# A change to a kernel

A Trainium2 kernel in Tile. Each change is traced through the code before it is run; then its result is given, and at the end why.

## The inputs

From the reference program:

~~~python
D_MODEL = 1024
BATCH = 1
SEQ = 512
DEPTH = 1
N_MEM = 256
EPS = 1e-6
MLSTM_HEADS = 4
MLSTM_HEAD_DIM = D_MODEL // MLSTM_HEADS
MLSTM_DIM = MLSTM_HEADS * MLSTM_HEAD_DIM
MLSTM_CHUNK = 128
CONV_WIDTH = 4
SGU_GROUPS = 8
SGU_GROUP_DIM = D_MODEL // SGU_GROUPS
SGU_DIM = SGU_GROUPS * SGU_GROUP_DIM
SGU_CHUNK = 128
N_BRANCH = 2
IN_WIDTHS = (2 * MLSTM_DIM, MLSTM_DIM, MLSTM_DIM, MLSTM_HEADS, MLSTM_HEADS, SGU_DIM, SGU_DIM, N_BRANCH * D_MODEL)
IN_DIM = sum(IN_WIDTHS)
SPLIT_POINTS = tuple(int(s) for s in np.cumsum(IN_WIDTHS)[:-1])
XATTN_HEADS = 4
XATTN_HEAD_DIM = D_MODEL // XATTN_HEADS
XATTN_DIM = XATTN_HEADS * XATTN_HEAD_DIM
MOE_GROUPS = 4
EXPERTS_PER_GROUP = 8
N_EXPERTS = MOE_GROUPS * EXPERTS_PER_GROUP
MOE_TOPK = 2
EXPERT_FF = D_MODEL // 2
MOE_BLOCK = 128
kernel_name = 'hybrid_mlstm_sgu_xattn_hmoe'
~~~

The reference program's inputs, by name, type and shape:

~~~text
x: float32 [1, 512, 1024]
mem: float32 [1, 256, 1024]
norm_mix_g: float32 [1, 1024]
w_in: float32 [1, 1024, 8200]
b_gate: float32 [1, 2048]
b_if: float32 [1, 8]
conv_w: float32 [1, 4, 2048]
conv_b: float32 [1, 2048]
mh_norm_g: float32 [1, 1024]
sgu_norm_g: float32 [1, 1024]
w_s: float32 [1, 8, 128, 128]
b_s: float32 [1, 8, 128]
w_out: float32 [1, 1024, 1024]
norm_x_g: float32 [1, 1024]
norm_mem_g: float32 [1, 1024]
w_xq: float32 [1, 1024, 1024]
w_xkv: float32 [1, 1024, 2048]
w_xo: float32 [1, 1024, 1024]
norm_moe_g: float32 [1, 1024]
w_rg: float32 [1, 1024, 4]
b_rg: float32 [1, 4]
w_re: float32 [1, 1024, 32]
b_re: float32 [1, 32]
w1: float32 [1, 32, 1024, 512]
w3: float32 [1, 32, 1024, 512]
w2: float32 [1, 32, 512, 1024]
norm_f_g: float32 [1024]
~~~

## The kernel

This version passes the check below. Parts that the changes do not touch are left out, as marked.

~~~python
from collections import deque
from contextlib import ExitStack
import numpy as np
import concourse.bass as bass
import concourse.tile as tile
from concourse import mybir
from concourse._compat import with_exitstack
import concourse._compat as _compat
def _warn_once_fixed(msg, *args, **kwargs):
    pass
_compat.warn_once_per_call_stack = _warn_once_fixed
_compat.log.warn_once_per_call_stack = _warn_once_fixed
try:
    import concourse.bass as _b
    _b.log.warn_once_per_call_stack = _warn_once_fixed
except Exception:
    pass
F32 = mybir.dt.float32
F32R = mybir.dt.float32r
BF = mybir.dt.bfloat16
I32 = mybir.dt.int32
AF = mybir.ActivationFunctionType
OP = mybir.AluOpType
AX = mybir.AxisListType
P = 128
D = 1024
S = 512
T = S // P
NMEM = 256
TM = NMEM // P
H = 4
DH = 256
EPS = 1e-6
NE = 32
FF = 512
CAP = 64
BIG = 1e30
SLOT = 2048
NSLOT = 15
LATE = 1
NAMES = {}
@with_exitstack
def trunk(ctx: ExitStack, tc: tile.TileContext, a: dict, out: bass.AP, dbg=None):
    nc = tc.nc
    PE, DV, AC, PO = nc.tensor, nc.vector, nc.scalar, nc.gpsimd
    cst = ctx.enter_context(tc.tile_pool(name="cst", bufs=1))
    big = ctx.enter_context(tc.tile_pool(name="big", bufs=1))
    psp = ctx.enter_context(tc.tile_pool(name="psp", bufs=1, space=bass.MemoryType.PSUM))
    ctx.enter_context(tc.manual_schedule())
    def dump(name, ap):
        if dbg is not None and name in dbg:
            nc.sync.dma_start(dbg[name], ap)
    def view(pool, shape, dt, name, tag, bufs, width):
        free = shape[1:]
        NAMES.setdefault(tag, set()).add(name)
        n = int(np.prod(free))
        t = pool.tile([P, n], dt, name=name, tag=tag, bufs=bufs, padded_shape=[P, width])[0:shape[0]]
        if len(free) == 2:
            t = t.rearrange("p (a b) -> p a b", b=free[1])
        elif len(free) == 3:
            t = t.rearrange("p (a b c) -> p a b c", b=free[1], c=free[2])
        return t
    def slot(shape, dt=F32, name="m8"):
        return view(big, shape, dt, name, "m8", NSLOT, SLOT * (2 if dt == BF else 1))
    def k4(shape, dt=F32, name="k4"):
        return view(big, shape, dt, name, "k4", 6, 1028)
    def k2(shape, dt=F32, name="k2"):
        return view(big, shape, dt, name, "k2", 11, (S + 3) * (2 if dt == BF else 1))
    def sm(shape, dt=F32, name="sm"):
        return view(big, shape, dt, name, "sm", 24, 16)
    def md(shape, dt=F32, name="md"):
        return view(big, shape, dt, name, "md", 8, 128)
    def bank(shape, dt=F32, name="ps"):
        return view(psp, shape, dt, name, "ps", 8, 512)
    def rows(w, r0, n, c0, nc_):
        return w[r0:r0 + n, c0:c0 + nc_].rearrange("(k p) c -> p k c", p=P)
    w_in, w_out, w_xq, w_xkv, w_xo = (a[n][0] for n in ("w_in", "w_out", "w_xq", "w_xkv", "w_xo"))
    x_sb = cst.tile([P, T, D], F32, name="x_sb")
    xr = a["x"][0].rearrange("(t p) d -> p t d", p=P)
    def load_x(t):
        nc.sync.dma_start(x_sb[:, t], xr[:, t])
    load_x(0)
    def bcast(v, n, tl):
        nc.gpsimd.dma_start(tl, bass.AP(tensor=v.tensor, offset=v.offset, ap=[[0, P], [1, n]]))
    def gain(name, src, eng=None):
        g = k4([P, D], name=name)
        (eng or nc.gpsimd).dma_start(g, bass.AP(tensor=src.tensor, offset=src.offset, ap=[[0, P], [1, D]]))
        return g
    g_mix = gain("g_mix", a["norm_mix_g"], nc.scalar)
    ident = cst.tile([P, P], F32, name="ident")
    PO.memset(ident, 0.0)
    PO.affine_select(ident, ident, pattern=[[-1, P]], base=0, channel_multiplier=1,
                     compare_op=OP.not_equal, fill=1.0)
    mhalf = cst.tile([P, 16], F32, name="mhalf")
    PO.memset(mhalf, -0.5)
    class Stream:
        def __init__(self, items):
            self.items, self.raw, self.cut = items, {}, {}
        def load(self, i):
            if i < len(self.items) and i not in self.raw:
                w, r0, c0 = self.items[i]
                t = slot([P, 4, 512], name="raw")
                nc.sync.dma_start(t, rows(w, r0, 512, c0, 512))
                self.raw[i] = t
        def split(self, i):
            if i < len(self.items) and i not in self.cut:
                self.load(i)
                raw = self.raw[i]
                hi = slot([P, 4, 512], F32R, name="whi")
                lo = slot([P, 4, 512], F32R, name="wlo")
                for q in range(2):
                    s = slice(2 * q, 2 * q + 2)
                    AC.copy(hi[:, s], raw[:, s])
                    DV.tensor_sub(lo[:, s], raw[:, s], hi[:, s].bitcast(F32))
                self.cut[i] = (hi, lo)
        def at(self, i):
            self.split(i)
            return self.cut[i]
        def ahead(self, i):
            self.split(i + 1)
            self.load(i + 2)
            self.load(i + 3)
    Q0, V0, O0, I0, U0, SV0, G0 = 0, 2048, 3072, 4096, 4104, 5128, 6152
    order = []
    def blk(w, c0):
        order.extend([(w, 0, c0), (w, 512, c0)])
# ... lines 127 to 147 left out
    def nxt():
        r = ws.at(pos[0])
        pos[0] += 1
        return r
    def ahead():
        ws.ahead(pos[0] - 1)
    side = deque()
    def pump(n=1):
        while n > 0 and side:
            try:
                next(side[0])
                n -= 1
            except StopIteration:
                side.popleft()
    def drain():
        pump(10 ** 6)
    def rstd_of(ssq, n, width):
        m = sm([P, n], name="ms")
        DV.tensor_scalar(m, ssq, 1.0 / width, EPS, op0=OP.mult, op1=OP.add)
        r = sm([P, n], name="rs")
        PO.tensor_tensor(r, m, mhalf[:, :n], op=OP.pow)
        return r
    def norm_tok(src, g, dst):
        ssq = sm([P, 1], name="ssq")
        AC.activation(dst, src, AF.Square, accum_out=ssq)
        r = rstd_of(ssq, 1, D)
        DV.scalar_tensor_tensor(dst, src, r, g, op0=OP.mult, op1=OP.mult)
    def transposed(src, hi, lo, t):
        ps = bank([P, 4, P], name="pT")
        for k in range(4):
            PE.transpose(ps[:, k], src[:, k * P:(k + 1) * P], ident)
        ts = slice(t * P, (t + 1) * P)
        AC.copy(hi[:, :, ts], ps)
        DV.tensor_sub(lo[:, :, ts], ps, hi[:, :, ts].bitcast(F32))
    def xparts(n=S):
        return ([slot([P, 4, n], F32R, name=f"xh{i}") for i in range(2)],
                [slot([P, 4, n], F32R, name=f"xl{i}") for i in range(2)])
    def turn(xs, parts, t):
        for i in range(2):
            transposed(xs[:, i * 512:(i + 1) * 512], parts[0][i], parts[1][i], t)
    def norms(n, src, g, parts):
        xs = None
        for t in range(n + 1):
            new = None
            if t < n:
                new = k4([P, D], name="xs")
                norm_tok(src(t), g, new)
            if xs is not None:
                turn(xs, parts, t - 1)
            xs = new
            yield
    def three(ps, lh, ll, rh, rl, first, last):
        PE.matmul(ps, lh, rh, start=first, stop=False)
        PE.matmul(ps, ll, rh, start=False, stop=False)
        PE.matmul(ps, lh, rl, start=False, stop=last)
    def tok_unit(ps, parts, kh, w, t, first, last):
        hi, lo = w
        ts = slice(t * P, (t + 1) * P)
        for k in range(4):
            three(ps, parts[0][kh][:, k, ts], parts[1][kh][:, k, ts], hi[:, k], lo[:, k],
                  first and k == 0, last and k == 3)
    def block_tok(parts, evac, nt=T, pre=None, pumps=1):
        ps = {}
        for kh in range(2):
# ... lines 212 to 214 left out
            for t in range(nt):
                if kh == 0:
                    if pre:
                        pre(t)
                    ps[t] = bank([P, 512], name="acc")
                tok_unit(ps[t], parts, kh, w, t, kh == 0, kh == 1)
                if kh == 1:
                    evac(t, ps[t])
                if pre and t == 0:
                    ahead()
                pump(pumps)
    def block_T(parts, evac, pumps=1):
        ps = {}
        for kh in range(2):
            hi, lo = nxt()
            ahead()
            for m in range(4):
                if kh == 0:
                    ps[m] = bank([P, 512], name="acc")
                ms = slice(m * P, (m + 1) * P)
                for k in range(4):
                    first, last = kh == 0 and k == 0, kh == 1 and k == 3
                    xh, xl = parts[0][kh][:, k], parts[1][kh][:, k]
                    PE.matmul(ps[m], hi[:, k, ms], xh, start=first, stop=False)
                    PE.matmul(ps[m], hi[:, k, ms], xl, start=False, stop=False)
                    PE.matmul(ps[m], lo[:, k, ms], xh, start=False, stop=last)
                if kh == 1:
                    evac(m, ps[m])
# ... lines 243 to 250 left out
    def norm0(t):
        x0[t] = k4([P, D], name="xs")
        norm_tok(x_sb[:, t], g_mix, x0[t])
    norm0(0)
    ws.split(0)
    vrow = md([96, P], name="vrow")
    nc.scalar.dma_start(vrow[0:64], a["conv_w"][0].rearrange("j (c p) -> (j c) p", p=P))
    nc.scalar.dma_start(vrow[64:80], a["conv_b"][0].rearrange("(c p) -> c p", p=P))
    nc.scalar.dma_start(vrow[80:88], a["b_s"][0])
    nc.scalar.dma_start(vrow[88:96], a["norm_moe_g"][0].rearrange("(c p) -> c p", p=P))
    vec = cst.tile([P, 96], F32, name="vec")
    wif = cst.tile([P, 8, 8], F32, name="wif")
    nc.scalar.dma_start(wif, w_in[:, I0:I0 + 8].rearrange("(k p) c -> p k c", p=P))
    bif = cst.tile([64, 1], F32, name="bif")
    b_if = a["b_if"]
    nc.scalar.dma_start(bif[0:4], b_if[0, 0:4].rearrange("(h o) -> h o", o=1))
    nc.scalar.dma_start(bif[32:36], b_if[0, 4:8].rearrange("(h o) -> h o", o=1))
    maskbig = md([P, P], name="maskbig")
    PO.memset(maskbig, 0.0)
    PO.affine_select(maskbig, maskbig, pattern=[[1, P]], base=0, channel_multiplier=-1,
                     compare_op=OP.is_ge, fill=BIG)
    sel = k2([4, 4, P], name="sel")
    PO.memset(sel, 1.0)
    PO.affine_select(sel, sel, pattern=[[-1, 4], [0, P]], base=0, channel_multiplier=1,
                     compare_op=OP.is_equal, fill=0.0)
    ones_r = md([4, P], name="ones_r")
    PO.memset(ones_r, 1.0)
    def pre0(t):
        if t + 1 < T:
            norm0(t + 1)
        turn(x0[t], xn, t)
# ... lines 282 to 286 left out
    def v_block(hb):
        for hh in range(2):
            vt[2 * hb + hh] = k4([P, T, DH + 1], name="v")
            PO.memset(vt[2 * hb + hh][:, :, DH:DH + 1], 1.0)
        def evac(t, ps):
            for hh in range(2):
                AC.copy(vt[2 * hb + hh][:, t, 0:DH], ps[:, hh * DH:(hh + 1) * DH])
        block_tok(xn, evac, pre=pre0 if hb == 0 else None)
    def qk_block(hb, which):
        dst = slot([P, 4, S], name="qk")
        qk[which, hb] = dst
        def evac(m, ps):
            cb = which * 8 + hb * 4 + m
            xp = k2([P, S + 3], name="xp")
            PO.memset(xp[:, 0:3], 0.0)
            AC.copy(xp[:, 3:], ps)
            acc = k2([P, S], name="cacc")
            AC.activation(acc, ps, AF.Identity, bias=vec[:, 64 + cb:65 + cb],
                          scale=vec[:, 48 + cb:49 + cb])
            for j in (2, 1, 0):
                DV.scalar_tensor_tensor(acc, xp[:, j:j + S], vec[:, j * 16 + cb:j * 16 + cb + 1],
                                        acc, op0=OP.mult, op1=OP.add)
            AC.activation(dst[:, m], acc, AF.Silu)
        block_T(xn, evac)
    def if_block():
# ... lines 312 to 319 left out
        ps = bank([P, S], name="pif")
# ... lines 321 to 331 left out
        AC.activation(e, e, AF.Exp, scale=-1.0)
        AC.activation(e, e, AF.Ln, bias=1.0)
        DV.scalar_tensor_tensor(f, f, 0.0, e, op0=OP.min, op1=OP.subtract)
# ... lines 335 to 368 left out
        cols = cst.tile([P, 14, 4], F32, name="cols")
# ... lines 370 to 419 left out
    def o_block(hb):
        og[hb] = slot([P, T, 512], name="og")
        def evac(t, ps):
            AC.activation(og[hb][:, t], ps, AF.Sigmoid)
        block_tok(xn, evac)
    def gate_evac(c0, use):
        bg = k2([P, 512], name="bg")
        bcast(a["b_gate"][0, c0:c0 + 512], 512, bg)
        def evac(t, ps):
            z = k2([P, 512], name="gz")
            DV.tensor_tensor(z, ps, bg, op=OP.add)
            AC.activation(z, z, AF.Sigmoid)
            use(t, z)
        return evac
# ... lines 434 to 437 left out
        PO.affine_select(wsn, wsn, pattern=[[0, 8], [-1, P]], base=0, channel_multiplier=1,
                         compare_op=OP.is_ge, fill=0.0)
        sgw["t"] = slot([P, 8, P], name="wsT")
        for _ in range(4):
# ... lines 442 to 463 left out
        def use(t, z, hb=hb):
            DV.tensor_mul(og[hb][:, t], og[hb][:, t], z)
# ... lines 466 to 471 left out
    svq = cst.tile([P, 2, T], F32, name="svq")
    def sv_block(hb):
        sv[hb] = slot([P, T, 512], name="sv")
        def evac(t, ps):
            AC.activation(sv[hb][:, t], ps, AF.Gelu_apprx_tanh)
            sq = k2([P, 512], name="sq")
            AC.activation(sq, sv[hb][:, t], AF.Square, accum_out=svq[:, hb, t:t + 1])
        block_tok(xn, evac)
# ... lines 480 to 483 left out
    DV.tensor_add(svs, svq[:, 0], svq[:, 1])
    svr = rstd_of(svs, T, D)
    for hb in range(2):
        for t in range(T):
            DV.scalar_tensor_tensor(sv[hb][:, t], sv[hb][:, t], svr[:, t:t + 1],
                                    g_sgu[:, hb * 512:(hb + 1) * 512], op0=OP.mult, op1=OP.mult)
    ub = {}
    yT = None
    def u_block(hb):
        ub[hb] = slot([P, T, 512], name="ub")
        def evac(t, ps):
            AC.activation(ub[hb][:, t], ps, AF.Gelu_apprx_tanh)
        block_tok(xn, evac)
    def mix(hb):
        for gl in range(4):
            g = hb * 4 + gl
            gs = slice(gl * P, (gl + 1) * P)
            ps = bank([P, T, P], name="mixp")
            PE.matmul(ps, sgw["t"][:, g], sv[hb][:, :, gs], start=True, stop=True)
            DV.scalar_tensor_tensor(ub[hb][:, :, gs], ps, vec[:, 80 + g:81 + g], ub[hb][:, :, gs],
                                    op0=OP.add, op1=OP.mult)
            yield
    for hb in range(2):
        u_block(hb)
        side.append(mix(hb))
        def use(t, z, hb=hb):
            DV.tensor_mul(z, z, ub[hb][:, t])
            DV.tensor_add(ya[hb][:, t], ya[hb][:, t], z)
        block_tok(xn, gate_evac(D + hb * 512, use))
        drain()
    yT = xparts()
    def half_tok(parts, kh, c, pumps=1):
        w = nxt()
        ahead()
        for t in range(T):
            ps = bank([P, 512], name="acc")
            tok_unit(ps, parts, kh, w, t, True, True)
            xs = x_sb[:, t, c * 512:(c + 1) * 512]
            DV.tensor_add(xs, xs, ps)
            pump(pumps)
# ... lines 524 to 527 left out
    def side_y1():
        for t in range(T):
            transposed(ya[1][:, t], yT[0][1], yT[1][1], t)
            yield
# ... lines 532 to 534 left out
    def mem_src(t):
        return mem_sb[t]
    for t in range(TM):
        mem_sb[t] = k4([P, D], name="mem")
        nc.gpsimd.dma_start(mem_sb[t], a["mem"][0, t * P:(t + 1) * P])
    side.append(side_y1())
# ... lines 541 to 546 left out
    drain()
    dump("x1", x_sb)
    w1, w3, w2 = a["w1"][0], a["w3"][0], a["w2"][0]
    wt = {}
    def half_load(w, r0, nr, name):
        k = nr // P
        t = slot([P, k, 2048 // k], name=name)
        nc.sync.dma_start(t, w(r0, nr))
        return t
    def block_loads(tag, e):
        def of(w):
            if isinstance(e, int):
                return lambda r0, n: w[e, r0:r0 + n].rearrange("(k p) c -> p k c", p=P)
            return lambda r0, n: w[bass.ds(e, 1), r0:r0 + n].rearrange("o (k p) c -> p (o k) c", p=P)
        r = []
        for kh in range(2):
            for n, w in (("1", w1), ("3", w3)):
                r.append(((tag, n, kh), lambda w=w, kh=kh, n=n: half_load(of(w), kh * 512, 512, "we" + n)))
        for kh in range(2):
            r.append(((tag, "2", kh), lambda kh=kh: half_load(of(w2), kh * 256, 256, "we2")))
        return r
    todo = deque()
    for e in range(NE):
        todo.extend(block_loads(e, e))
    def moe_load(n):
        for _ in range(min(n, len(todo))):
            k, f = todo.popleft()
            wt[k] = f()
# ... lines 575 to 577 left out
    def later(f):
        yield
        f()
        yield
    side.append(norms(T, lambda t: x_sb[:, t], g_x, xq_in))
    for c in range(4):
        def evac(t, ps, c=c):
            if c >= 2:
                AC.copy(vm[:, t, (c - 2) * 512:(c - 1) * 512], ps)
                return
            kr = k2([P, 512], name="kr")
            AC.copy(kr, ps)
            def turn_k():
                pt = bank([P, 4, P], name="pT")
                for k in range(4):
                    PE.transpose(pt[:, k], kr[:, k * P:(k + 1) * P], ident)
                DV.tensor_copy(kt[:, 4 * c:4 * c + 4, t * P:(t + 1) * P], pt)
            side.append(later(turn_k))
# ... lines 596 to 599 left out
    def attn(hb):
        pTs, prs = {}, {}
        def score(hh, tp):
            h = 2 * hb + hh
            ps = bank([P, 2, NMEM], name="xs")
            for tt in range(2):
                t = 2 * tp + tt
                for c in range(2):
                    PE.matmul(ps[:, tt], qx[hb][:, 2 * hh + c, t * P:(t + 1) * P],
                              kt[:, 2 * h + c], start=c == 0, stop=c == 1)
            nm = sm([P, 2], name="nm")
            DV.tensor_reduce(nm, ps, axis=AX.X, op=OP.max, negate=True)
            DV.tensor_scalar(nm, nm, DH ** -0.5, None, op0=OP.mult)
            pr = k2([P, 2, NMEM], name="pr")
            sms = sm([P, 2], name="sms")
            for tt in range(2):
                AC.activation(pr[:, tt], ps[:, tt], AF.Exp, bias=nm[:, tt:tt + 1], scale=DH ** -0.5,
                              accum_out=sms[:, tt:tt + 1])
            rc = sm([P, 2], name="rcx")
            DV.reciprocal(rc, sms)
            for tt in range(2):
                DV.tensor_scalar(pr[:, tt], pr[:, tt], rc[:, tt:tt + 1], None, op0=OP.mult)
            prs[hh, tp] = pr
        def turn_p(hh, tp):
            if tp == 0:
                pTs[hh] = k4([P, TM, S], name="pT_sb")
            pr = prs[hh, tp]
            pt = bank([P, TM, 2, P], name="pT")
            for m in range(TM):
                for tt in range(2):
                    PE.transpose(pt[:, m, tt], pr[:, tt, m * P:(m + 1) * P], ident)
            AC.copy(pTs[hh][:, :, tp * 256:(tp + 1) * 256], pt.rearrange("p m a b -> p m (a b)"))
        def pv(hh, eb):
            h = 2 * hb + hh
            ps = bank([P, S], name="po")
            for m in range(TM):
                PE.matmul(ps, vm[:, m, h * DH + eb * P:h * DH + (eb + 1) * P], pTs[hh][:, m],
                          start=m == 0, stop=m == TM - 1)
            kk = 2 * hh + eb
            AC.copy(oT[0][hb][:, kk], ps)
            DV.tensor_sub(oT[1][hb][:, kk], ps, oT[0][hb][:, kk].bitcast(F32))
        for f, hh, i in ((score, 0, 0), (score, 0, 1), (score, 1, 0), (turn_p, 0, 0), (score, 1, 1),
# ... lines 642 to 645 left out
    for hb in range(2):
        qx[hb] = slot([P, 4, S], name="qx")
        def evac(m, ps, hb=hb):
            AC.copy(qx[hb][:, m], ps)
        block_T(xq_in, evac, pumps=2)
        drain()
# ... lines 652 to 654 left out
    drain()
    moe_load(5)
    wr = cst.tile([P, 8, 36], F32, name="wr")
    nc.gpsimd.dma_start(wr[:, :, 0:4], a["w_rg"][0].rearrange("(k p) c -> p k c", p=P))
    nc.gpsimd.dma_start(wr[:, :, 4:36], a["w_re"][0].rearrange("(k p) c -> p k c", p=P))
    br = cst.tile([P, 36], F32, name="br")
    bcast(a["b_rg"][0], 4, br[:, 0:4])
    bcast(a["b_re"][0], 32, br[:, 4:36])
    io8 = cst.tile([P, 8], F32, name="io8")
    PO.iota(io8, pattern=[[1, 8]], base=-8, channel_multiplier=0, allow_small_or_imprecise_dtypes=True)
    io64 = cst.tile([P, CAP], F32, name="io64")
    PO.iota(io64, pattern=[[1, CAP]], base=0, channel_multiplier=0, allow_small_or_imprecise_dtypes=True)
    io7 = cst.tile([P, 7], F32, name="io7")
    PO.iota(io7, pattern=[[CAP, 7]], base=CAP, channel_multiplier=0, allow_small_or_imprecise_dtypes=True)
    io32 = cst.tile([P, NE], F32, name="io32")
    PO.iota(io32, pattern=[[1, NE]], base=0, channel_multiplier=0, allow_small_or_imprecise_dtypes=True)
    tri = cst.tile([P, P], BF, name="tri")
    PO.memset(tri, 1.0)
    PO.affine_select(tri, tri, pattern=[[1, P]], base=0, channel_multiplier=-1, compare_op=OP.is_gt, fill=0.0)
    identb = cst.tile([P, P], BF, name="identb")
    AC.copy(identb, ident)
    onesb = cst.tile([P, P], BF, name="onesb")
    PO.memset(onesb, 1.0)
    g_col = vec[:, 88:96]
    DV.tensor_tensor(wr, wr, g_col[:, :, None].to_broadcast([P, 8, 36]), op=OP.mult)
    lg = cst.tile([P, T, 36], F32, name="lg")
    ssq2 = cst.tile([P, T, 2], F32, name="ssq2")
    x3 = []
    xT, rr, xd = {}, {}, {}
    def r_half(t, i):
        ps = bank([P, 4, P], name="pT")
        for k in range(4):
            PE.transpose(ps[:, k], x_sb[:, t, (4 * i + k) * P:(4 * i + k + 1) * P], ident)
        sq = k2([P, 512], name="sq")
        AC.activation(sq, x_sb[:, t, i * 512:(i + 1) * 512], AF.Square, accum_out=ssq2[:, t, i:i + 1])
        xT[t, i] = k2([P, 4, P], name="xT")
        AC.copy(xT[t, i], ps)
        if i == 1:
            sq_ = sm([P, 1], name="sq2")
            DV.tensor_add(sq_, ssq2[:, t, 0:1], ssq2[:, t, 1:2])
            rr[t] = rstd_of(sq_, 1, D)
    def r_logits(t):
        pl = bank([P, 36], name="pl")
        for k in range(8):
            PE.matmul(pl, xT[t, k // 4][:, k % 4], wr[:, k], start=k == 0, stop=k == 7)
        DV.scalar_tensor_tensor(lg[:, t], pl, rr[t], br, op0=OP.mult, op1=OP.add)
    def r_parts0(t):
        AC.activation(x3[0][:, t], x_sb[:, t], AF.Copy, scale=rr[t])
        xd[t] = k4([P, D], name="xd")
        if t < T - 1:
            DV.scalar_tensor_tensor(xd[t], x_sb[:, t], rr[t], x3[0][:, t], op0=OP.mult, op1=OP.subtract)
        else:
            AC.activation(xd[t], x_sb[:, t], AF.Copy, scale=rr[t])
            PO.tensor_tensor(xd[t], xd[t], x3[0][:, t], op=OP.subtract)
    def r_parts1(t):
        AC.copy(x3[1][:, t], xd[t])
        PO.tensor_tensor(x3[2][:, t], xd[t], x3[1][:, t], op=OP.subtract)
    def routing(i):
        yield
        for t in range(T):
            r_half(t, i)
            if i == 1 and t >= 1:
                r_logits(t - 1)
                r_parts0(t - 1)
                r_parts1(t - 1)
            yield
    side.append(routing(0))
    half_tok(oT, 1, 0)
    moe_load(NSLOT - 12)
    x3.extend(slot([P, T, D], BF, name=f"x3{i}") for i in range(3))
    side.append(routing(1))
    half_tok(oT, 1, 1)
    drain()
    r_logits(T - 1)
    r_parts0(T - 1)
    r_parts1(T - 1)
    moe_load(4)
    dump("x2", x_sb)
    dump("lg", lg)
    def b2(ap, shape):
        return ap.to_broadcast(shape)
    def first_max(v, n, nm):
        m = sm([P, T, 1], name="mx" + nm)
        DV.tensor_reduce(m, v, axis=AX.X, op=OP.max)
        eq = md([P, T, n], name="eq" + nm)
        DV.tensor_tensor(eq, v, b2(m, [P, T, n]), op=OP.is_equal)
        io = io8[:, None, 0:n].to_broadcast([P, T, n])
        DV.tensor_tensor(eq, eq, io, op=OP.mult)
        ix = sm([P, T, 1], name="ix" + nm)
        DV.tensor_reduce(ix, eq, axis=AX.X, op=OP.min)
        oh = md([P, T, n], name="oh" + nm)
        DV.tensor_tensor(oh, io, b2(ix, [P, T, n]), op=OP.is_equal)
        return m, oh
    gl, el = lg[:, :, 0:4], lg[:, :, 4:36]
    gm, goh = first_max(gl, 4, "g")
    em = md([P, T, 4, 8], name="em")
    DV.tensor_tensor(em, el.rearrange("p t (g e) -> p t g e", g=4),
                     goh[:, :, :, None].to_broadcast([P, T, 4, 8]), op=OP.mult)
    eg = md([P, T, 8], name="eg")
    DV.tensor_reduce(eg, em.rearrange("p t g e -> p t e g"), axis=AX.X, op=OP.add)
    m1, oh1 = first_max(eg, 8, "1")
    eg2 = md([P, T, 8], name="eg2")
    DV.scalar_tensor_tensor(eg2, oh1, -3e38, eg, op0=OP.mult, op1=OP.add)
    m2, oh2 = first_max(eg2, 8, "2")
    def spread(dst, src):
        DV.tensor_tensor(dst.rearrange("p t (g e) -> p t g e", g=4),
                         goh[:, :, :, None].to_broadcast([P, T, 4, 8]),
                         src[:, :, None, :].to_broadcast([P, T, 4, 8]), op=OP.mult)
    ch = md([P, T, 8], name="ch")
    DV.tensor_add(ch, oh1, oh2)
    A = cst.tile([P, T, NE], BF, name="A")
    spread(A, ch)
    pp = bank([P, 5, NE], name="pp")
    for t in range(T + 1):
        for s in range(min(t + 1, T)):
            PE.matmul(pp[:, t], tri if s == t else onesb, A[:, s], start=s == 0,
                      stop=s == min(t, T - 1))
    off_ = md([P, T, NE], name="offm")
    DV.tensor_scalar(off_, A, 4096.0, -4096.0, op0=OP.mult, op1=OP.add)
    posm = cst.tile([P, T, NE], F32, name="posm")
    DV.tensor_tensor(posm, pp[:, 0:T], off_, op=OP.add)
    dump("posm", posm)
    def gating():
        ge = md([P, T, 4], name="gexp")
        DV.tensor_tensor(ge, gl, b2(gm, [P, T, 4]), op=OP.subtract)
        AC.activation(ge, ge, AF.Exp)
        gs = sm([P, T, 1], name="gsum")
        DV.tensor_reduce(gs, ge, axis=AX.X, op=OP.add)
        dd = sm([P, T, 1], name="dd")
        DV.tensor_sub(dd, m2, m1)
        AC.activation(dd, dd, AF.Exp)
        den = sm([P, T, 1], name="den")
        DV.scalar_tensor_tensor(den, dd, 1.0, gs, op0=OP.add, op1=OP.mult)
        g1 = sm([P, T, 1], name="g1")
        DV.reciprocal(g1, den)
        g2 = sm([P, T, 1], name="g2")
        DV.tensor_mul(g2, g1, dd)
        gt8 = md([P, T, 8], name="gt8")
        DV.tensor_tensor(gt8, oh1, b2(g1, [P, T, 8]), op=OP.mult)
        gt8b = md([P, T, 8], name="gt8b")
        DV.tensor_tensor(gt8b, oh2, b2(g2, [P, T, 8]), op=OP.mult)
        DV.tensor_add(gt8, gt8, gt8b)
        gate = md([P, T, NE], name="gate")
        spread(gate, gt8)
        for i in range(3):
            DV.tensor_copy(g3[:, :, :, i], gate)
            if i < 2:
                DV.tensor_sub(gate, gate, g3[:, :, :, i])
        nx = k2([P, NE, 7], name="nx")
        cnt = md([P, NE], name="cntf")
        DV.tensor_copy(cnt, pp[:, T])
        DV.tensor_tensor(nx, cnt[:, :, None].to_broadcast([P, NE, 7]),
                         io7[:, None, :].to_broadcast([P, NE, 7]), op=OP.is_gt)
        nxr = md([P, NE], name="nxr")
        DV.tensor_reduce(nxr, nx, axis=AX.X, op=OP.add)
        DV.tensor_copy(flag, nxr)
        one = md([P, NE], name="one")
        DV.tensor_scalar(one, io32, float(LATE), None, op0=OP.is_ge)
        DV.tensor_sub(nxr, nxr, one)
        DV.tensor_scalar(nxr, nxr, 0.0, None, op0=OP.max)
        DV.memset(one, 1.0)
        DV.tensor_tensor_scan(cume, one, nxr, 0.0, op0=OP.mult, op1=OP.add)
    g3 = cst.tile([P, T, NE, 3], BF, name="g3")
    cume = cst.tile([P, NE], F32, name="cume")
    flag = cst.tile([P, NE], I32, name="flag")
    def over(j, name):
        le = md([P, NE], name="le")
        DV.tensor_scalar(le, cume, j, None, op0=OP.is_le)
        ej = sm([P, 1], name="ej")
        DV.tensor_reduce(ej, le, axis=AX.X, op=OP.add)
        DV.tensor_tensor(le, le, cume, op=OP.mult)
        b = sm([P, 1], name="bj")
        DV.tensor_reduce(b, le, axis=AX.X, op=OP.max)
        DV.tensor_sub(b, b, j)
        DV.tensor_scalar(b, b, float(CAP), -float(CAP), op0=OP.mult, op1=OP.add)
        lt = sm([P, 1], name="lt")
        DV.tensor_scalar(lt, ej, float(LATE), -float(CAP), op0=OP.is_ge, op1=OP.mult)
        DV.tensor_add(b, b, lt)
        oe = md([P, NE], name="oe")
        DV.tensor_scalar(oe, io32, ej, None, op0=OP.is_equal)
        ei = cst.tile([P, 1], I32, name="ei" + name)
        DV.tensor_scalar(ei, ej, float(NE - 1), None, op0=OP.min)
        pr = md([P, T, NE], name="opr")
        DV.tensor_tensor(pr, posm, oe[:, None, :].to_broadcast([P, T, NE]), op=OP.mult)
        cur = cst.tile([P, T, 1], F32, name="cur" + name)
        DV.tensor_reduce(cur, pr, axis=AX.X, op=OP.add)
        DV.tensor_scalar(cur, cur, b, None, op0=OP.add)
        gg = cst.tile([P, T, 1, 3], BF, name="gov" + name)
        gp = k2([P, T, 3, NE], name="gp")
        for t in range(T):
            DV.tensor_tensor(gp[:, t], g3[:, t].rearrange("p e q -> p q e"),
                             oe[:, None, :].to_broadcast([P, 3, NE]), op=OP.mult)
        with nc.allow_low_precision("one of the summands is not zero"):
            DV.tensor_reduce(gg[:, :, 0], gp, axis=AX.X, op=OP.add)
        return ei, cur, gg
    def onehot(oh, i, ps_):
        DV.tensor_tensor(oh[:, :, i], io64[:, None, :].to_broadcast([P, T, CAP]),
                         ps_.to_broadcast([P, T, CAP]), op=OP.is_equal)
    def gather(oh, i, n, xg, h, ps=None):
        if ps is None:
            ps = bank([P, 4, n * CAP], name="pg")
        for k in range(4):
            kk = 4 * h + k
            for t in range(T):
                for q in range(3):
                    PE.matmul(ps[:, k], x3[q][:, t, kk * P:(kk + 1) * P],
                              oh[:, t, i:i + n].rearrange("p n c -> p (n c)"),
                              start=t == 0 and q == 0, stop=t == T - 1 and q == 2)
        DV.tensor_tensor(xg[:, 4 * h:4 * h + 4, i * CAP:(i + n) * CAP], ps,
                         g_col[:, 4 * h:4 * h + 4, None].to_broadcast([P, 4, n * CAP]), op=OP.mult)
    def gates_of(oh, gs_, pg=None):
        n = len(gs_)
        if pg is None:
            pg = bank([P, n, 3], name="pgate")
        for i, g in enumerate(gs_):
            for t in range(T):
                PE.matmul(pg[64:128, i], oh[:, t, i], g(t), start=t == 0, stop=t == T - 1)
        gc = sm([P, n], name="gc")
        DV.tensor_reduce(gc[64:128], pg[64:128], axis=AX.X, op=OP.add)
        return gc
    def slots_T(oh, n):
        pt = bank([P, T, P], BF, name="pOT")
        for t in range(T):
            PE.transpose(pt[0:n * CAP, t], oh[:, t].rearrange("p n c -> p (n c)"), identb)
        oT_ = k2([P, T, P], F32R, name="ohT")
        AC.copy(oT_[0:n * CAP], pt[0:n * CAP])
        return oT_
    def up(w, xg, par, loads=0, ps=None):
        if ps is None:
            ps = bank([P, FF], name="h13")
        xs_ = slice(par * CAP, (par + 1) * CAP)
        for k in range(8):
            for i, n in enumerate("13"):
                PE.matmul(ps[i * 64:(i + 1) * 64], xg[:, k, xs_], w[n, k // 4][:, k % 4],
                          start=k == 0, stop=k == 7)
            if k % 4 == 3:
                moe_load(loads)
        return ps
    def act(ps, gc):
        si = k2([P, FF], name="si")
        AC.activation(si[64:128], ps[0:64], AF.Silu)
        hh = k2([P, FF], name="hh")
        DV.scalar_tensor_tensor(hh[64:128], ps[64:128], gc, si[64:128], op0=OP.mult, op1=OP.mult)
        return hh
    def turn_h(hh, pt=None):
        if pt is None:
            pt = bank([P, 4, 64], name="phT")
        for f in range(4):
            PE.transpose(pt[:, f], hh[64:128, f * P:(f + 1) * P], ident[64:128, 64:128])
        hT = k2([P, 4, 64], name="hT")
        AC.copy(hT, pt)
        return hT
    def down(w, hT, po=None):
        if po is None:
            po = bank([P, 512], name="po")
        for f in range(4):
            for dh in range(2):
                PE.matmul(po[dh * 64:(dh + 1) * 64], hT[:, f], w["2", f // 2][:, f % 2, dh * 512:(dh + 1) * 512],
                          start=f == 0, stop=f == 3)
        return po
    def parts(po, o_h, o_l, par):
        for dh in range(2):
            d_, s_ = slice(par * 64, par * 64 + 64), slice(dh * 64, dh * 64 + 64)
            AC.copy(o_h[dh][d_], po[s_])
            DV.tensor_sub(o_l[dh][d_], po[s_], o_h[dh][d_].bitcast(F32))
    def combine(oT_, o_h, o_l, n, ts=range(T)):
        r = slice(0, n * CAP)
        for t in ts:
            for dh in range(2):
                cs = slice(dh * 512, (dh + 1) * 512)
                ps = bank([P, 512], name="pc")
                PE.matmul(ps, oT_[r, t], o_h[dh][r], start=True, stop=False)
                PE.matmul(ps, oT_[r, t], o_l[dh][r], start=False, stop=True)
                DV.tensor_add(x_sb[:, t, cs], x_sb[:, t, cs], ps)
    def halves(f, name):
        t = f([P, 2, 512], F32R, name=name)
        return [t[:, 0], t[:, 1]]
    def block(w, pos_, gate_):
        pa, pb = bank([P, 512], name="pa"), bank([P, 512], name="pb")
        oh = k2([P, T, 1, CAP], BF, name="oh")
        onehot(oh, 0, pos_)
        xg = k2([P, 8, CAP], name="xg1")
        for h in range(2):
            gather(oh, 0, 1, xg, h, pa[:, 0:4 * CAP].rearrange("p (k c) -> p k c", k=4))
        gc = gates_of(oh, [gate_], pb[:, 0:3].rearrange("p (n q) -> p n q", n=1))
        oT_ = slots_T(oh, 1)
        hh = act(up(w, xg, 0, ps=pa), gc[64:128, 0:1])
        po = down(w, turn_h(hh, pb[:, 0:4 * CAP].rearrange("p (k c) -> p k c", k=4)), pa)
        o_h, o_l = (k2([P, 512], F32R, name=n) for n in ("o_h", "o_l"))
        for dh in range(2):
            d_, cs = slice(dh * 64, dh * 64 + 64), slice(dh * 512, (dh + 1) * 512)
            AC.copy(o_h[0:64], po[d_])
            DV.tensor_sub(o_l[0:64], po[d_], o_h[0:64].bitcast(F32))
            for t in range(T):
                PE.matmul(pb, oT_[0:64, t], o_h[0:64], start=True, stop=False)
                PE.matmul(pb, oT_[0:64, t], o_l[0:64], start=False, stop=True)
                DV.tensor_add(x_sb[:, t, cs], x_sb[:, t, cs], pb)
    def of_expert(e):
        return {k[1:]: v for k, v in wt.items() if k[0] == e}
    oh = k2([P, T, 2, CAP], BF, name="oh")
    onehot(oh, 0, posm[:, :, 0:1])
    xg = k4([P, 8, 2 * CAP], name="xg")
    for h in range(2):
        gather(oh, 0, 1, xg, h)
    onehot(oh, 1, posm[:, :, 1:2])
    gating()
    gc = None
    late = None
    NB = NE // 2
    for p in range(NB):
        for par in range(2):
            e = 2 * p + par
            w = of_expert(e)
            ps = up(w, xg, par, 2 if e < LATE else 0)
            if gc is None:
                gc = gates_of(oh, [lambda t, e=e: g3[:, t, e] for e in (0, 1)])
                for h in range(2):
                    gather(oh, 1, 1, xg, h)
            hh = act(ps, gc[64:128, par:par + 1])
            if par == 0:
                if late:
                    combine(*late, ts=(0, 1))
                hT = turn_h(hh)
                oT_ = slots_T(oh, 2)
                if late:
                    combine(*late, ts=(2, 3))
                    late = None
                if p + 1 < NB:
                    ohn = k2([P, T, 2, CAP], BF, name="oh")
                    for i in range(2):
                        onehot(ohn, i, posm[:, :, e + 2 + i:e + 3 + i])
            elif p + 1 < NB:
                xgn = k4([P, 8, 2 * CAP], name="xg")
                gather(ohn, 0, 2, xgn, 0)
                hT = turn_h(hh)
                gcn = gates_of(ohn, [lambda t, f=f: g3[:, t, f] for f in (e + 1, e + 2)])
                gather(ohn, 0, 2, xgn, 1)
            else:
                hT = turn_h(hh)
            po = down(w, hT)
            if par == 0:
                o_h = halves(k4, "o_h")
                o_l = halves(k4, "o_l")
            parts(po, o_h, o_l, par)
            if e < LATE:
                moe_load(2)
                continue
            if e == NE - 1:
                combine(oT_, o_h, o_l, 2)
            again = nc.values_load(flag[0:1, e:e + 1], min_val=0, max_val=7)
            with tc.If(again > 0):
                pos2 = sm([P, T, 1], name="pos2")
                DV.tensor_scalar(pos2, posm[:, :, e:e + 1], -float(CAP), None, op0=OP.add)
                block(w, pos2, lambda t, e=e: g3[:, t, e])
            moe_load(6)
        late = (oT_, o_h, o_l, 2)
        if p + 1 < NB:
            oh, xg, gc = ohn, xgn, gcn
        if p == NB - 2:
            g_f = gain("g_f", a["norm_f_g"])
    total = cst.tile([P, 1], I32, name="total")
    DV.tensor_copy(total, cume[:, NE - 1:NE])
    more = nc.values_load(total[0:1, 0:1], min_val=0, max_val=NE)
    jt = cst.tile([P, 1], F32, name="jt")
    PO.memset(jt, 0.0)
    with tc.For_i(0, more):
        ei1, cur1, gov1 = over(jt, "1")
        ov1 = nc.values_load(ei1[0:1, 0:1], engines=[mybir.EngineType.SP], min_val=0, max_val=NE - 1)
        w = {k[1:]: f() for k, f in block_loads("x", ov1)}
        block(w, cur1, lambda t: gov1[:, t, 0])
        DV.tensor_scalar(jt, jt, 1.0, None, op0=OP.add)
    dump("x3", x_sb)
    of = out[0].rearrange("(t p) d -> p t d", p=P)
    for t in range(T):
        y = k4([P, D], name="yo")
        norm_tok(x_sb[:, t], g_f, y)
        nc.sync.dma_start(of[:, t], y)
_INS = ['x', 'mem', 'norm_mix_g', 'w_in', 'b_gate', 'b_if', 'conv_w', 'conv_b', 'mh_norm_g', 'sgu_norm_g',
        'w_s', 'b_s', 'w_out', 'norm_x_g', 'norm_mem_g', 'w_xq', 'w_xkv', 'w_xo', 'norm_moe_g', 'w_rg', 'b_rg',
        'w_re', 'b_re', 'w1', 'w3', 'w2', 'norm_f_g']
def kernel(**inputs):
    import concourse.bacc as _bacc
    from concourse.bass_utils import run_bass_kernel_spmd as _run
    nc = _bacc.Bacc("TRN2", target_bir_lowering=False, num_devices=1)
    arrays, args = {}, {}
    for name in _INS:
        v = np.ascontiguousarray(inputs[name])
        arrays[f"in_{name}"] = v
        args[name] = nc.dram_tensor(f"in_{name}", v.shape, mybir.dt.from_np(v.dtype), kind="ExternalInput").ap()
    o = nc.dram_tensor("out_0", (1, S, D), F32, kind="ExternalOutput").ap()
    with tile.TileContext(nc) as tc:
        trunk(tc, args, o)
    r = _run(nc, [arrays], core_ids=[0])
    return r.results[0]["out_0"]
~~~

## The check

Each version is built for the chip and then run in the instruction-level simulator with its race detector on. The run must end, and the outputs must be finite and agree with the reference within bounds. A version can fail by a data race, a semaphore race, a deadlock, NaN or inf, wrong values, a read of memory that it has not written, or a refusal by the build. The simulator fills memory that was never written with NaN and refuses most reads of bytes that still belong to an earlier tile. Tile gives a tile its slot at its first write; tiles of one tag take their slots in the order in which the code first writes them, while other ready work may be reordered; a deadlock over slots is found when the kernel is built.

## Change 1, to the kernel above

~~~diff
--- before.py
+++ after.py
@@ -36,8 +36,8 @@
 CAP = 64
 BIG = 1e30
 SLOT = 2048
-NSLOT = 15
-LATE = 1
+NSLOT = 17
+LATE = 2
 NAMES = {}
 @with_exitstack
 def trunk(ctx: ExitStack, tc: tile.TileContext, a: dict, out: bass.AP, dbg=None):
@@ -63,7 +63,7 @@
     def slot(shape, dt=F32, name="m8"):
         return view(big, shape, dt, name, "m8", NSLOT, SLOT * (2 if dt == BF else 1))
     def k4(shape, dt=F32, name="k4"):
-        return view(big, shape, dt, name, "k4", 6, 1028)
+        return view(big, shape, dt, name, "k4", 5, 1028)
     def k2(shape, dt=F32, name="k2"):
         return view(big, shape, dt, name, "k2", 11, (S + 3) * (2 if dt == BF else 1))
     def sm(shape, dt=F32, name="sm"):
@@ -711,13 +711,15 @@
         PO.tensor_tensor(x3[2][:, t], xd[t], x3[1][:, t], op=OP.subtract)
     def routing(i):
         yield
-        for t in range(T):
+        for t in range(T - 1):
             r_half(t, i)
             if i == 1 and t >= 1:
                 r_logits(t - 1)
                 r_parts0(t - 1)
-                r_parts1(t - 1)
+                if t >= 2:
+                    r_parts1(t - 2)
             yield
+        r_half(T - 1, i)
     side.append(routing(0))
     half_tok(oT, 1, 0)
     moe_load(NSLOT - 12)
@@ -725,8 +727,12 @@
     side.append(routing(1))
     half_tok(oT, 1, 1)
     drain()
+    r_logits(T - 2)
+    r_parts0(T - 2)
     r_logits(T - 1)
+    r_parts1(T - 3)
     r_parts0(T - 1)
+    r_parts1(T - 2)
     r_parts1(T - 1)
     moe_load(4)
     dump("x2", x_sb)
@@ -940,15 +946,16 @@
         oT_ = slots_T(oh, 1)
         hh = act(up(w, xg, 0, ps=pa), gc[64:128, 0:1])
         po = down(w, turn_h(hh, pb[:, 0:4 * CAP].rearrange("p (k c) -> p k c", k=4)), pa)
-        o_h, o_l = (k2([P, 512], F32R, name=n) for n in ("o_h", "o_l"))
-        for dh in range(2):
-            d_, cs = slice(dh * 64, dh * 64 + 64), slice(dh * 512, (dh + 1) * 512)
-            AC.copy(o_h[0:64], po[d_])
-            DV.tensor_sub(o_l[0:64], po[d_], o_h[0:64].bitcast(F32))
-            for t in range(T):
-                PE.matmul(pb, oT_[0:64, t], o_h[0:64], start=True, stop=False)
-                PE.matmul(pb, oT_[0:64, t], o_l[0:64], start=False, stop=True)
-                DV.tensor_add(x_sb[:, t, cs], x_sb[:, t, cs], pb)
+        o_h = [k2([P, 512], F32R, name="o_h") for _ in range(2)]
+        o_l = [k2([P, 512], F32R, name="o_l") for _ in range(2)]
+        parts(po, o_h, o_l, 0)
+        for t in range(T):
+            for dh in range(2):
+                cs = slice(dh * 512, (dh + 1) * 512)
+                ps = (pb, pa)[dh]
+                PE.matmul(ps, oT_[0:64, t], o_h[dh][0:64], start=True, stop=False)
+                PE.matmul(ps, oT_[0:64, t], o_l[dh][0:64], start=False, stop=True)
+                DV.tensor_add(x_sb[:, t, cs], x_sb[:, t, cs], ps)
     def of_expert(e):
         return {k[1:]: v for k, v in wt.items() if k[0] == e}
     oh = k2([P, T, 2, CAP], BF, name="oh")
~~~

### Trace

1. Inventory, in diff order.
 - `NSLOT` 15→17 (tag `m8`, 8192 B a slot, also read by `moe_load(NSLOT - 12)`); `LATE` 1→2 (read by `up`'s load count, the `continue`, `gating`, `over`).
 - `k4` bufs 6→5 (4112 B a slot, 4128 if rounded to 32 B).
 - `routing`: loop to `T - 1`, `r_parts1` one tile later, trailing `r_half(T - 1, i)` with no yield after it. Touches `xd` (k4), `xT` (k2), `rr`, `x3`.
 - After `drain()`: the remaining logits and parts for tiles 1..3.
 - `block`: two `o_h` and two `o_l` (k2), `parts(po, ..., 0)`, output matmuls alternating between `pb` and `pa`.

2. Space. Growth is 2·8192 − 4128 = 12256 B per partition.
 - `m8`: 17·8192 = 139264. `k4`: 5·4112 = 20560, or 20640 at 4128 if rounded to 32 B. `k2`: 11·2060, rounded to 2080 each = 22880. `sm`: 24·64 = 1536. `md`: 8·512 = 4096. Sum 188416.
 - `cst`, first part: `x_sb` 16384, `ident` 512, `mhalf` 64, `vec` 384, `wif` 256, `bif` 32, `cols` 224, `svq` 32, `wr` 1152, `br` 160, `io8` 32, `io64` 256, `io7` 32, `io32` 128. Sum 19648.
 - `cst`, rest: `tri`, `identb`, `onesb` 768; `lg` 576; `ssq2` 32; `A` 256; `posm` 512; `g3` 768; `cume` and `flag` 256; five small tiles 160. Sum 3328.
 - Total 188416 + 22976 = 211392 B. The Trainium skill's SBUF page leaves about 208 KiB after the descriptor scratch. The margin is about 1,400 B, so the printed tiles fit. A further `cst` tile in the omitted lines would eat into it; that is not visible.

3. Do five `k4` slots suffice at the start? Live at `v_block(0)`: `g_mix`, `x0[0]`, `vt[0]`, `vt[1]`, which is four. `pre0(0)` writes `x0[1]`, the fifth, then `turn(x0[0], ...)` frees one. `pre0(1)` writes `x0[2]` into that slot. After `norm0(3)` and the last turn, `g_mix` and every `x0` are free, so `vt[2]` and `vt[3]` fit. What `mlstm` and `sgu_prep` take from `k4` is left out, so the slots there cannot be judged.

4. Later `k4` users.
 - Memory norms: two `mem` tiles, a gain and `xs` make four; the second `xs` comes after `mem[0]` was consumed. A `g_x` fetched early still makes five.
 - `attn`: `pT_sb` per head, two per `hb`.
 - Expert loop at par 1: `xg`, `o_h`, `o_l`, `xgn` make four. Next p, par 0: late `o_h`, `o_l` and `xg` are held; `combine(*late, ts=(2, 3))` is written before `halves(k4, "o_h")`, so the late pair is released by work already written.
 - p = 14 adds `g_f`: old pair, `xgn`, `g_f` are four after `xg` is done. In p = 15 the new `o_h` takes the fifth slot and `o_l` a slot of the combined pair. No new tile needs a slot held by work written after it.

5. Does every routing tile get all its stages? With T = 4, `routing(1)` gives: t=0 half 0; t=1 half 1, logits 0, parts0 0; t=2 half 2, logits 1, parts0 1, parts1 0; then half 3. The tail gives logits 2, parts0 2, logits 3, parts1 1, parts0 3, parts1 2, parts1 3. Each of the four tiles has every stage once, and each `parts1(t)` follows `parts0(t)`.

6. Could `r_half` be traced ahead of the residual add it depends on? In `half_tok(oT, 1, 0)` the pumps after t = 0..3 give an empty yield, then halves 0, 1, 2 of i = 0. The first pump of `half_tok(oT, 1, 1)` runs `r_half(3, 0)`, meets `StopIteration`, and since `n` is not reduced goes on to the empty yield of `routing(1)`. That half reads columns 0:512, which the c = 0 pass finished. Pumps after t = 1, 2, 3 give halves 0, 1, 2 of i = 1, each behind its own `DV.tensor_add(xs, xs, ps)`; `r_half(3, 1)` comes in `drain()`. `parts0(0)` reads all of `x_sb[:, 0]`, by then complete.

7. Pools in routing. `xd`: at most two live (0,1; 1,2; 2,3). `xT`: at `r_half(1, 1)` six are live plus `sq`, seven of 11; at `r_half(3, 1)` four plus `sq`. `rr[2]` and `rr[3]` wait inside 24 `sm` slots. None is short.

8. `m8` around `x3`. Loads before the experts: 5 + (17−12) + 4 = 14, plus three `x3` = 17. When `x3` is first written: 10 weight tiles, two `oT` tiles of kh = 1, current `whi`/`wlo` = 14, plus three = 17. The last four loads wait for `oT` and `whi`/`wlo`, whose readers, the c = 1 matmuls, are already written. The next pair is split inside `ahead()` of the earlier `half_tok`, ahead of the extra loads.

9. `LATE = 2` and the loads. Fourteen tiles cover experts 0, 1 and two of expert 2. In e = 0, `up` frees `w1`, `w3` at k = 3 and loads two, again two at k = 7, then `moe_load(2)` after `down`: 20. e = 1 does likewise: 26. Expert 2 needs 18. The `continue` at e = 1 only ends the inner body; `late = (oT_, o_h, o_l, 2)` still runs.

10. Is overflow of expert 1 still handled, and only once? Its `If` is gone. `gating` subtracts `io32 >= LATE`, so experts 0 and 1 keep all extra blocks in `cume`. `over` adds −64 only where `ej >= LATE`. For expert 1 the first extra block therefore starts at offset −64, for expert 2 in the loop at −128, its −64 block having run in the `If`. The bounds agree: 1024 assignments give at most 16 extra blocks, below `max_val=NE`.

11. `block`, k2. It writes ten tiles: `oh`, `xg1`, `ohT`, `si`, `hh`, `hT`, two `o_h`, two `o_l`. Outside, the pair's `oT_` and `ohn` are held: 12 names against 11 slots. Is that a cycle? By `o_h`, `oh` was last read by `slots_T` and the gates, `xg1` by `up`, both earlier in the same body. Live at the peak: 2 + `ohT` + 4 = 7, with slots coming from the free pool. In the loop body `gp` is consumed before `block`.

12. `block`, PSUM. `po` is `pa`. `parts(po, o_h, o_l, 0)` reads `po[0:64]` and `po[64:128]` for both halves before any output matmul, so overwriting `pa` at dh = 1 destroys nothing unread; Tile orders that write behind ScalarE's and VectorE's reads. `pb` held `phT`, read by `AC.copy(hT, pt)`. Each product opens with `start=True`, which by the Trainium skill's PSUM page clears the bits and overwrites, so no old sum leaks in. The next t's write to a bank follows `tensor_add`'s read of it through Tile's bank tracking; PE into one bank while VectorE reads the other is no collision.

13. Operands there. `o_h[dh][0:64]` and `o_l[dh][0:64]` are F32R, written on partitions 0:64 by `parts` with par = 0; K = 64 matches `oT_[0:64, t]`, written by `AC.copy(oT_[0:n * CAP], ...)` with n = 1. Partitions 64..127 stay unwritten and unread. `cs` matches dh.

14. Weighing. The printed lines show no fault. The riskiest new access is the dh = 1 matmul into `pa`, which also held `po`; the complete `parts(po, o_h, o_l, 0)` ahead of the loop closes it. What remains open is five `k4` slots through the omitted `mlstm` lines and the space margin of about 1,400 B. The forecast is a pass.

Verdict before the run: it passes the check (chance of passing: 77 in 100).

### Result

The version deadlocked.

~~~text
DeadlockException: Deadlock detected!
Tile oh_5320 (needed by I-5315, BassTileConditionalBlock from kernel.py::1012) is waiting for a slot of tag 'k2' of pool 'big' (bufs=11); only 2 of that tag's slots are held (by ohT_5265, oh_5283), but this control-flow block can't start until as many are free as its body uses.
If the tiles on a line above must be live at the same time, raise bufs= for their tag or give some of them another tag.
  line 1052, in kernel: with tile.TileContext(nc) as tc:
~~~

## Trying a fix

Tag `k2` has 11 slots. The message names `oh_5320`, the first `k2` tile of a conditional block, and says `ohT_5265` and `oh_5283` hold two. Those are the pair's `oT_` and `ohn`, read after the `If`, so 9 slots are free. `block` writes `oh`, `xg1`, `ohT`, `si`, `hh`, `hT`, two `o_h` and two `o_l`: ten. The block starts only with as many free as its body uses, so the peak of seven in step 11 does not help. The old body wrote eight; the two-element `o_h` and `o_l` lists set it off. A repair must take one tile from the body. A twelfth slot costs 2080 B against a margin of about 1,400 B. In `act`, `si` is last read by the operation that writes `hh`, so the product can land in `si`.

~~~diff
--- before.py
+++ after.py
@@ -900,7 +900,6 @@
         si = k2([P, FF], name="si")
         AC.activation(si[64:128], ps[0:64], AF.Silu)
-        hh = k2([P, FF], name="hh")
-        DV.scalar_tensor_tensor(hh[64:128], ps[64:128], gc, si[64:128], op0=OP.mult, op1=OP.mult)
-        return hh
+        DV.scalar_tensor_tensor(si[64:128], ps[64:128], gc, si[64:128], op0=OP.mult, op1=OP.mult)
+        return si
     def turn_h(hh, pt=None):
         if pt is None:
~~~

The body now writes nine `k2` tiles, exactly the nine left beside `ohT` and `ohn`; later conditionals hold the same two or fewer. The final loop adds `gp`, ten of 11. The in-place product uses identical access patterns, as the convolution's `acc` already does, and `turn_h` reads only partitions 64:128. No space is added. The fit has no spare slot, and the margin of about 1,400 B with omitted lines could still hide a fault. A pass is likelier. Chance of passing: 84 in 100.

The patched version passed the check.

The run confirms that nine `k2` tiles beside two held ones let the conditional start; the patched version was not run on a chip. The patch cures the fault for the check and keeps the two pairs and the alternating banks. It gives up only the separate `hh` tile. "A repair must take one tile from the body" is too strong: a twelfth `k2` slot, with space taken from another tag, would also meet the count.

## Why change 1 failed

The deciding rule is in the message: a control-flow block across whose entry other tiles of a tag are held needs, before it starts, as many free slots of that tag as its body first writes tiles. Slots that tiles inside the body would release later do not count towards that entry.

Before the change the same lines were protected by a single `o_h` and a single `o_l`, each reused for both values of `dh`. With the two tiles held outside, that made ten of 11.

On a chip. The build stops while the instructions are being ordered, so no program exists and nothing reaches a chip.

The trace in hindsight. Step 11 went wrong. It reached the exact place and wrote "12 names against 11 slots", then closed it with "Live at the peak: 2 + `ohT` + 4 = 7, with slots coming from the free pool". It assumed that the recycling of slots inside the body of an `If` is enough, as it is in straight-line code.

The call sits under `with tc.If(again > 0):`, and Tile schedules such a block as one discrete unit that does not interleave with instructions outside. Under this kernel's `manual_schedule()`, no held tile whose reader is written after the `If` can come free for it. Counting the names written in the body against the slots free at its entry shows the shortage before the run.

Step 14 then left this place out of its open risks and named the `pa` matmul, the `k4` slots and the space margin instead. The message blames none of them, and the patched version passed with five `k4` slots, 17 `m8` slots and that matmul unchanged.

To carry over. When a change adds tiles to the body of a Tile `If` or loop across whose entry other tiles of the tag are held, add every tile of that tag that the body first writes to the tiles held, and compare that sum with `bufs`; the peak of tiles live inside the body is not enough.
